# A change to a kernel

A Trainium2 kernel in raw Bass. Each change is traced through the code before it is run; then its result is given, and at the end why.

## The inputs

From the reference program:

~~~python
D_MODEL = 1024
BATCH = 1
SEQ = 1024
DEPTH = 1
DEC_BATCH = 1
DEC_SEQ = 64
PAST_LEN = 512
CHUNK = 64
D_A = 512
D_B = 512
CONV_A = 31
CONV_B = 3
D_FF = 2816
CONV_F = 3
D_IN = 2 * D_A + 3 * D_B + 2 * D_MODEL
RMS_EPS = 1e-6
LN_EPS = 1e-5
kernel_name = "gated_parallel_conv_streaming_encoder"
_drawn_inputs = setup_inputs
def setup_inputs(seed: int = 0) -> dict:
    key = jax.random.key(seed)
    ks = jax.random.split(key, 24)
    f32 = jnp.float32
    nrm = lambda k, shape, s: jax.random.normal(k, shape, f32) * s
    return {
        "x_prompt": nrm(ks[0], (BATCH, SEQ, D_MODEL), 1.0),
        "x_sample": nrm(ks[1], (DEC_BATCH, DEC_SEQ, D_MODEL), 1.0),
        "cache_conv_a": nrm(ks[2], (DEPTH, DEC_BATCH, CONV_A - 1, D_A), 0.5),
        "cache_conv_b": nrm(ks[3], (DEPTH, DEC_BATCH, CONV_B - 1, D_B), 0.5),
        "cache_ffn_conv": nrm(ks[4], (DEPTH, DEC_BATCH, CONV_F - 1, D_FF), 0.5),
        "norm1_g": 1.0 + nrm(ks[5], (DEPTH, D_MODEL), 0.02),
        "w_in": nrm(ks[6], (DEPTH, D_MODEL, D_IN), D_MODEL ** -0.5),
        "b_gate": nrm(ks[7], (DEPTH, 2 * D_MODEL), 0.02),
        "dw_a": nrm(ks[8], (DEPTH, CONV_A, D_A), CONV_A ** -0.5),
        "b_dw_a": nrm(ks[9], (DEPTH, D_A), 0.02),
        "ln_a_g": 1.0 + nrm(ks[10], (DEPTH, D_A), 0.02),
        "ln_a_b": nrm(ks[11], (DEPTH, D_A), 0.02),
        "w_a_out": nrm(ks[12], (DEPTH, D_A, D_MODEL), D_A ** -0.5),
        "dw_b": nrm(ks[13], (DEPTH, CONV_B, D_B), CONV_B ** -0.5),
        "w_b_out": nrm(ks[14], (DEPTH, D_B, D_MODEL), D_B ** -0.5),
        "w_o": nrm(ks[15], (DEPTH, D_MODEL, D_MODEL), D_MODEL ** -0.5),
        "norm2_g": 1.0 + nrm(ks[16], (DEPTH, D_MODEL), 0.02),
        "w_up": nrm(ks[17], (DEPTH, D_MODEL, 2 * D_FF), D_MODEL ** -0.5),
        "dw_f": nrm(ks[18], (DEPTH, CONV_F, D_FF), CONV_F ** -0.5),
        "w_down": nrm(ks[19], (DEPTH, D_FF, D_MODEL), D_FF ** -0.5),
        "final_g": 1.0 + nrm(ks[20], (D_MODEL,), 0.02),
    }
def setup_inputs(seed=0):
    import zlib
    import numpy as np
    out = dict(_drawn_inputs(seed))
    spreads = {}
    factors = {'b_gate': 8.0,
     'b_dw_a': 4.783,
     'ln_a_g': 7.39,
     'ln_a_b': 8.0,
     'norm2_g': 2.858,
     'final_g': 8.677,
     'cache_conv_b': 3.299}
    for name, (base, spread) in spreads.items():
        noise = np.random.default_rng([zlib.crc32(name.encode()), seed]).standard_normal(out[name].shape)
        drawn = base * np.exp(spread * noise) if base else spread * noise
        out[name] = __import__('jax').numpy.asarray(drawn.astype(out[name].dtype))
    for name, factor in factors.items():
        out[name] = (out[name] * factor).astype(out[name].dtype)
    return out
~~~

## The kernel

This version passes the check below. Parts that the changes do not touch are left out, as marked.

~~~python
from contextlib import ExitStack
import concourse.bass as bass
from concourse import mybir
F32 = mybir.dt.float32
F32R = mybir.dt.float32r
ALU = mybir.AluOpType
ACT = mybir.ActivationFunctionType
P = 128
CHUNKS = 3
def streaming_encoder(nc: bass.Bass, ins, outs):
    D = ins["x_prompt"].shape[2]
    NP = ins["x_prompt"].shape[1]
    NS = ins["x_sample"].shape[1]
    TAPS_A, DA = ins["dw_a"].shape[1:]
    TAPS_B, DB = ins["dw_b"].shape[1:]
    TAPS_F, DF = ins["dw_f"].shape[1:]
    RMS_EPS, LN_EPS = 1e-6, 1e-5
    KD, KA, KB, KF = D // P, DA // P, DB // P, DF // P
    HA, H = TAPS_A - 1, TAPS_B - 1
    assert TAPS_F == TAPS_B == 3 and KA == KB == 4 and KD == 8 and KF % 2 == 0
    P0 = 2 * H
    S0 = P0 + NP
    W = S0 + NS
    CW = W // CHUNKS
    assert CW * CHUNKS == W and CW % 2 == 0 and CW <= 512
    UW = 2 * HA + NP + NS
    CVW = UW - HA
    US = 2 * HA + NP
    CS = HA + NP
    TILES = [(0, r, P, P0 + r) for r in range(0, NP, P)] + [(1, 0, NS, S0)]
    NT = len(TILES)
    SW = NT * P
    T3 = NT // CHUNKS
    CUTS = [P0] + [P0 + T3 * P * c for c in range(1, CHUNKS)] + [W]
# ... lines 35 to 40 left out
    N_WO = N_P2 + 2 * KD
    N_F = N_WO + KD
    G = KF // 2
    X_A, Y_A = 0, NT // 2
    X_B, Y_B = X_A + KA, Y_A + KA
    X_P1, Y_P1 = X_B + 3 * KB // 2, Y_B + 3 * KB // 2
    X_P2, Y_P2 = X_P1 + KD, Y_P1 + KD
# ... lines 48 to 54 stand in the diff
    S_LNR = S_VAR + 1
    S_XT = S_LNR + 2
    S_STATE = S_XT + NT
    S_MS = S_STATE + 1
# ... lines 59 to 64 stand in the diff
        [("dw_a", TAPS_A * KA), ("b_dw_a", KA)],
        [("cache_conv_a", HA * KA), ("cache_conv_b", H * KB)],
# ... lines 67 to 71 left out
        pack_rows.append(sum(r for _, r in pack))
        assert pack_rows[-1] <= P and n % 2 == 0
        for name, rows in pack:
# ... lines 75 to 79 left out
    def place(name, shape, dtype, offset=None):
        size = 4
        for s in shape[1:]:
            size *= s
        if offset is None:
            offset = at[0]
            at[0] += -(-size // 64) * 64
            assert at[0] <= nc.sbuf_usable_end
# ... lines 88 to 120 stand in the diff
    EB = EA + CVW
    EC = EB + SW
# ... lines 123 to 126 left out
    stream = res[:, :].rearrange("p (c n) -> p c n", c=KD)
    x_slot = [xr[:, s * D:(s + 1) * D] for s in range(3)]
# ... lines 129 to 135 stand in the diff
    ST_B = 2 * HA * KA
    ST_F = ST_B + 2 * H * KB
    def every(ap, first, count, step, k):
        return ap[:, first:first + count * step].rearrange("p (r c) -> p r c", c=step)[:, :, bass.ds(k, 1)]
# ... lines 140 to 148 stand in the diff
        x_in = [sem(f"x_in{s}") for s in range(3)]
        xr_in = [sem(f"xr_in{s}") for s in range(2)]
        params_in, g1_in, gf_in = sem("params_in"), sem("g1_in"), sem("gf_in")
        w_in = [sem("w_in0"), sem("w_in1")]
        wd_in = sem("wd_in")
        stored = sem("stored")
# ... lines 155 to 161 stand in the diff
        warm = sem("warm")
        ss_done, sq_done, silu_done, state_done = sem("ss_done"), sem("sq_done"), sem("silu_done"), sem("state_done")
        xhat_done, hist_done, u_part, tap_done = sem("xhat_done"), sem("hist_done"), sem("u_part"), sem("tap_done")
        b_step, ln_step, prod_done, stat_step = sem("b_step"), sem("ln_step"), sem("prod_done"), sem("stat_step")
        f_step, y_done = sem("f_step"), sem("y_done")
        wo_part, added_part = sem("wo_part"), sem("added_part")
        value_part, ac_part, qhi_part, qlo_part = sem("value_part"), sem("ac_part"), sem("qhi_part"), sem("qlo_part")
        last_added = sem("last_added")
        def last_wo(c):
            return (wo_part, c + 1) if c < CHUNKS - 1 else (unit_done, N_F)
        def last_wo_added(c):
# ... lines 173 to 178 stand in the diff
        def bank(b):
            return b[:, :, 0:CW]
# ... lines 181 to 186 left out
        def output_banks(t):
            b, first_bank = OUT_BANKS[t]
            return b[0:TILES[t][2], first_bank:first_bank + 2, :].rearrange("p b n -> p (b n)")
# ... lines 190 to 193 left out
        w_up_cols = ins["w_up"].rearrange("l (k p) c -> p (l k) c", p=P)
# ... lines 195 to 203 left out
        def _(sp):
# ... lines 205 to 210 left out
            def load(src, c, n0, per=0, i=0, first=False):
                s, k = n0 % 2, src.shape[1]
                if not first:
                    n = n0 + per * i
                    sp.wait_ge(wlo_done, n - 1)
                sp.dma_start(w_raw[:, s, 0:k * P].rearrange("p (k c) -> p k c", k=k),
                             src[:, :, bass.ds(c, P)]).then_inc(w_in[s], 16)
# ... lines 218 to 226 left out
            for k, pack in enumerate(PACKS):
                r = 0
                for name, rows in pack:
                    src = ins[name]
                    dims = " ".join("abcd"[:len(src.shape) - 1])
                    src = src.rearrange(f"{dims} (k p) -> ({dims} k) p", p=P)
# ... lines 233 to 242 left out
            for n0, gate, proj in ((N_P1, GB, w_b_cols), (N_P2, GA, w_a_cols)):
                with sp.Fori(1, KD // 2 + 1) as i:
                    load(w_in_cols, gate - 2 * P + 2 * P * i, n0 - 4, 4, i)
                    load(w_in_cols, gate - P + 2 * P * i, n0 - 3, 4, i)
                    load(proj, 2 * P * i - 2 * P, n0 - 2, 4, i)
                    load(proj, 2 * P * i - P, n0 - 1, 4, i)
# ... lines 249 to 263 stand in the diff
            for s, group in enumerate(("p", "s")):
                sp.dma_start(outs[f"new_conv_a_{group}"].rearrange("l b r (c p) -> (l b r c) p", p=P),
# ... lines 266 to 277 left out
        def _(pool):
# ... lines 279 to 302 left out
            pool.wait_ge(qlo_done, KB + 2 * KA)
            pool.memset(stream[:, :, 0:P0], 0.0).then_inc(pads_done, 1)
            pool.wait_ge(s_full, S_XT + NT - SKIP)
# ... lines 306 to 311 stand in the diff
                                   ALU.mult, ALU.add).then_inc(mean_done, 1)
# ... lines 313 to 316 left out
        def _(pe):
            def products(dst, w_at, a, cols, k, first, last):
                hi, lo = a
# ... lines 320 to 330 stand in the diff
                start = cols[0] - (c * CW if cuts is None else cuts[c])
# ... lines 332 to 348 stand in the diff
                    if c < len(hooks) and hooks[c]:
                        hooks[c]()
            def turn_params():
                pe.wait_ge(params_in, 16 * sum(len(p) for p in PACKS))
                pe.wait_ge(s_out, S_COLS)
                for k, rows in enumerate(pack_rows):
                    last = pe.transpose(S[:, 0, pack_at[k]:pack_at[k] + rows], packs[0:rows, k, :],
                                        ident[0:rows, 0:rows])
                last.then_inc(s_full, 1)
            def turn_input(t):
                rows = TILES[t][2]
                pe.wait_ge(xhat_done, t + 1)
                b, first_bank, free = (Y, 1, y_out) if t % 2 else (S, 0, s_out)
                if t >= 2:
                    pe.wait_ge(free, t // 2)
                for k in range(KD):
                    last = pe.transpose(b[:, first_bank + k // 4, (k % 4) * P:(k % 4) * P + rows],
# ... lines 366 to 376 left out
                def before(k):
                    if k == 0:
                        turned(need[c])
                    for t in turns.get((n, c, k), ()):
                        turn_input(t)
# ... lines 382 to 480 left out
            def ffn_in(c):
                return lambda k: pe.wait_ge(hlo_done, KD + KD * c + k + 1)
            def rms_columns():
# ... lines 484 to 486 left out
            def rms_row(part):
                def run():
                    if part == 0:
                        pe.wait_ge(stat_step, KD + 2)
# ... lines 491 to 520 stand in the diff
            pe.wait_ge(f_step, F_STEPS * (KF - 1) + 1)
            pe.wait_ge(s_out, S_FST)
            pe.transpose(S[0:2 * H * KF, 0, 0:P], state[:, ST_F:], ident[:, :]).then_inc(s_full, 1)
            def turn_output(t):
                _, _, rows, c0 = TILES[t]
# ... lines 526 to 531 left out
                for k in range(KD):
# ... lines 533 to 535 left out
                    pe.wait_ge(last_added, added)
# ... lines 537 to 544 stand in the diff
                    if (c, m) in TURN_BEFORE:
                        turn_output(TURN_BEFORE.index((c, m)))
                    j = c * KD + m
                    if j >= LAST_BANKS:
                        pe.wait_ge(last_added, j - LAST_BANKS + 1)
                    elif j < CHUNKS:
# ... lines 551 to 557 stand in the diff
        @block.scalar
        def _(act):
            act.wait_ge(const_done, 3)
            act.activation(state_rows[:, 0, 0:NT], half, ACT.Square).then_inc(warm, 1)
# ... lines 562 to 725 left out
            act.activation(state_rows[0:HA * KA, 0:2, :].rearrange("p a n -> p (a n)"), S[0:HA * KA, 0, 0:2 * P],
                           ACT.Copy).then_inc(state_done, 1)
# ... lines 728 to 789 stand in the diff
                if t >= XHAT:
# ... lines 791 to 794 left out
            def input_lo(t):
                _, _, rows, c0 = TILES[t]
# ... lines 797 to 872 left out
                def conv(a, b, done):
                    out = v_row[:, a:b]
                    dve.tensor_scalar(out, bw_in[:, a - H:b - H], col("dw_b", c), None, ALU.mult).then_inc(b_step, 1)
                    for k in range(1, TAPS_B):
                        dve.wait_ge(b_step, done + k)
                        dve.scalar_tensor_tensor(out, bw_in[:, a - H + k:b - H + k], col("dw_b", k * KB + c), out,
                                                 ALU.mult, ALU.add).then_inc(b_step, 1)
# ... lines 880 to 988 left out
            def add_residual(i, u):
                bk, out = ((X, x_out), (Y, y_out))[u]
# ... lines 991 to 998 left out
            with dve.Fori(0, KD // 2 - 1) as i:
                for u in range(2):
                    split_lo(N_WO + 2 + u, 2, i)
# ... lines 1002 to 1008 stand in the diff
                part = slice(c * CW, (c + 1) * CW)
                dve.wait_ge(*last_wo(c))
                dve.tensor_tensor(stream[:, KD - 1, part], Y[:, c, 0:CW], stream[:, KD - 1, part],
                                  ALU.add).then_inc(last_wo_added(c)[0], 1)
                for k in range(KD):
# ... lines 1014 to 1033 stand in the diff
                    dve.scalar_tensor_tensor(out, src, col("dw_f", k * KF + f), out,
                                             ALU.mult, ALU.add).then_inc(f_step, 1)
            def conv(f, k):
                if k:
                    dve.wait_ge(f_step, F_STEPS * f + 1 + k)
                conv_tap(f, k, P0, W)
# ... lines 1040 to 1046 stand in the diff
                    conv_tap(f, small, S0, S0 + H)
# ... lines 1048 to 1113 stand in the diff
            dve.wait_ge(f_step, F_STEPS * KF)
            for c in range(CHUNKS):
                part = slice(CUTS[c], CUTS[c + 1])
# ... lines 1117 to 1123 stand in the diff
                dve.scalar_tensor_tensor(out_rows[0:rows, t, :], output_banks(t), rs[0:rows, t:t + 1],
                                         gf_row[0:rows, :], ALU.mult, ALU.mult).then_inc(y_done, 1)
            dve.wait_ge(gf_in, 16)
            for c in range(CHUNKS):
# ... lines 1128 to 1137 stand in the diff
                final_norm(t)
_INS = ["x_prompt", "x_sample", "cache_conv_a", "cache_conv_b", "cache_ffn_conv", "norm1_g", "w_in", "b_gate",
# ... lines 1140 to 1143 left out
def kernel(**inputs):
# ... lines 1145 to 1154 left out
        depth, batch, rows, width = inputs[f"cache_{name}"].shape
        shapes[f"new_{name}_p"] = (depth, inputs["x_prompt"].shape[0], rows, width)
        shapes[f"new_{name}_s"] = (depth, batch, rows, width)
    ins = {n: nc.dram_tensor(f"in_{n}", arrays[f"in_{n}"].shape, F32, kind="ExternalInput").ap() for n in _INS}
# ... lines 1159 to 1162 left out
~~~

## The check

Each version is built for the chip and then run in the instruction-level simulator with its race detector on. The run must end, and the outputs must be finite and agree with the reference within bounds. A version can fail by a data race, a semaphore race, a deadlock, NaN or inf, wrong values, a read of memory that it has not written, or a refusal by the build. The simulator fills memory that was never written with NaN and refuses most reads of bytes that still belong to an earlier tile.

## Change 1, to the kernel above

~~~diff
--- before.py
+++ after.py
@@ -48,7 +48,7 @@
     X_WO, Y_WO = X_P2 + KD, Y_P2 + KD
     X_F0, Y_F0 = X_WO + KD // 2, Y_WO + KD // 2
     X_F1, Y_F1 = X_F0 + 2, Y_F0 + 2
-    X_DL = X_F1 + 6 * (G - 1)
+    X_DL = X_F1 + 2 * (G - 1)
     S_COLS = (NT + 1) // 2
     S_MEAN = S_COLS + 1
     S_VAR = S_MEAN + 2
@@ -59,6 +59,15 @@
     S_R2 = S_MS + 1
     S_FST = S_R2 + 2
     S_END = S_FST + 1
+    HN, MH, MW = (W - P0) // 2, KD // 2, KD // 2 * P
+    assert 2 * HN == W - P0 and HN % 4 == 0 and HN // 2 >= 256 and 2 * MW == D
+    M1, M2, M3, M4, M5, M6, M7 = range(7)
+    DOWN = [(m, j) for m in range(MH) for j in (M5, M1, M6, M2, M7, M3, M4)]
+    ND = len(DOWN)
+    RING = [CHUNKS + 1, 2 * CHUNKS, CHUNKS - 1, 0]
+    assert CHUNKS == 3 and ND % len(RING) == 0
+    R0 = 512 - HN // 2
+    assert R0 >= P0
     SKIP = (NT + 1) // 2
     Q_F = KB + 2 * KA
     PACKS = [
@@ -88,33 +97,27 @@
         return nc.alloc_sbuf_tensor_at(name, shape, dtype, offset=offset), offset
     h_hi, h_at = place("h_hi", [P, KD, W], F32R)
     h_lo, _ = place("h_lo", [P, KD, W], F32R)
-    q_hi, _ = place("q_hi", [P, KA, W], F32R)
-    q_lo, _ = place("q_lo", [P, KA, W], F32R)
-    mid, mid_at = place("mid", [P, KD * W], F32)
-    res, _ = place("res", [P, KD * W], F32)
-    w_raw, _ = place("w_raw", [P, 2, KD * P], F32)
-    w_hi, _ = place("w_hi", [P, 2, KD * P], F32R)
-    w_lo, _ = place("w_lo", [P, 2, KD * P], F32R)
-    t0, _ = place("t0", [P, W], F32)
-    t1, _ = place("t1", [P, W], F32)
-    xr, _ = place("xr", [P, 3 * D], F32)
     cols, _ = place("cols", [P, NC], F32)
     ident, _ = place("ident", [P, P], F32)
     ones, _ = place("ones", [P, P], F32)
     state, _ = place("state", [P, 2 * H * (KB + KF) + 2 * HA * KA], F32)
     state_rows, _ = place("state_rows", [P, 4, P], F32)
     stats, _ = place("stats", [P, 64], F32)
+    q_hi, q_at = place("q_hi", [P, KA, W], F32R)
+    q_lo, _ = place("q_lo", [P, KA, W], F32R)
+    mid, mid_at = place("mid", [P, KD * W], F32)
+    res, _ = place("res", [P, KD * W], F32)
+    w_raw, w_raw_at = place("w_raw", [P, 2, KD * P], F32)
+    w_hi, _ = place("w_hi", [P, 2, KD * P], F32R)
+    w_lo, w_lo_at = place("w_lo", [P, 2, KD * P], F32R)
+    t0, _ = place("t0", [P, W], F32)
+    t1, _ = place("t1", [P, W], F32)
+    xr, _ = place("xr", [P, 3 * D], F32)
     U_AT = KD * W - KA * UW
     u_in = mid[:, U_AT:].rearrange("p (c n) -> p c n", c=KA)
     merged = mid[:, :].rearrange("p (c n) -> p c n", c=KD)
     XHAT = 4
     assert XHAT * D <= U_AT
-    wd_raw = mid[:, 0:2 * D]
-    wd_hi, _ = place("wd_hi", [P, 2, D], F32R, mid_at + 4 * 2 * D)
-    wd_lo, _ = place("wd_lo", [P, 2, D], F32R, mid_at + 4 * 4 * D)
-    rb2 = mid[:, 6 * D:6 * D + W]
-    gf_row = mid[:, 6 * D + SW:7 * D + SW]
-    assert 7 * D + SW <= KD * W
     out_rows, _ = place("out_rows", [P, NT, D], F32, h_at)
     cv = res[:, 0:KA * CVW].rearrange("p (c n) -> p c n", c=KA)
     EA = KA * CVW
@@ -129,7 +132,45 @@
     sq = [xr[:, 0:CVW], xr[:, SW:SW + CVW]]
     diag = xr[:, SW:2 * SW]
     sq2 = xr[:, 0:SW]
-    sl, ac = xr[:, 0:W], xr[:, W:2 * W]
+    here = [q_at]
+    def stack(name, shape, dtype, over=None):
+        size = 4
+        for n in shape[1:]:
+            size *= n
+        offset = here[0]
+        if over is None:
+            here[0] += -(-size // 32) * 32
+            assert here[0] <= nc.sbuf_usable_end
+        else:
+            offset = over
+        return nc.alloc_sbuf_tensor_at(name, shape, dtype, offset=offset), offset
+    qk, qk_at = stack("qk", [P, 2, W], F32)
+    qk_lo, _ = stack("qk_lo", [P, 2, W], F32R, qk_at)
+    qt, qt_at = stack("qt", [P, 3, HN], F32)
+    qt_lo, _ = stack("qt_lo", [P, 3, HN], F32R, qt_at)
+    qb_hi, qb_at = stack("qb_hi", [P, 7, HN], F32R)
+    sum7, _ = stack("sum7", [P, MH, HN], F32)
+    wk, wk_at = stack("wk", [P, 4, MW], F32)
+    wk_lo, _ = stack("wk_lo", [P, 4, MW], F32R, wk_at)
+    ws, ws_at = stack("ws", [P, 3, MW], F32)
+    ws_lo, _ = stack("ws_lo", [P, 3, MW], F32R, ws_at)
+    wb_hi, wb_at = stack("wb_hi", [P, 7, MW], F32R)
+    assert here[0] <= mid_at + 4 * KD * W
+    wf_lo, _ = stack("wf_lo", [P, 2, KD * P], F32R, w_raw_at)
+    here[0] = w_lo_at
+    tf0, _ = stack("tf0", [P, W], F32)
+    tf1, _ = stack("tf1", [P, W], F32)
+    rb2_t, _ = stack("rb2", [P, W], F32)
+    sum1, _ = stack("sum1", [P, MH, HN], F32)
+    sum6, _ = stack("sum6", [P, MH, HN], F32)
+    qf_hi, _ = stack("qf_hi", [P, 2, W], F32R, qk_at)
+    qf_lo, _ = stack("qf_lo", [P, 2, W], F32R, qb_at)
+    ac_t, _ = stack("ac", [P, W], F32, qt_at)
+    wd_hi, _ = stack("wd_hi", [P, 2, D], F32R, wb_at)
+    gf_t, _ = stack("gf_row", [P, D], F32, ws_at)
+    sq_out, _ = stack("sq_out", [P, D], F32, h_at + 4 * NT * D)
+    rb2, sl, ac, gf_row = rb2_t[:, :], tf1[:, :], ac_t[:, :], gf_t[:, :]
+    wd_raw = wk[:, :, :].rearrange("p b c -> p (b c)")
     ss, ms, rs = stats[:, 0:NT], stats[:, NT:2 * NT], stats[:, 2 * NT:3 * NT]
     m9, r9 = stats[:, 3 * NT:4 * NT], stats[:, 4 * NT:5 * NT]
     half = stats[:, 5 * NT:6 * NT]
@@ -140,9 +181,8 @@
     def col(name, k):
         return cols[:, bass.ds(C[name] + k, 1)]
     with ExitStack() as ctx:
-        X = ctx.enter_context(nc.psum_tensor("X", [P, CHUNKS, 512], F32))
-        Y = ctx.enter_context(nc.psum_tensor("Y", [P, CHUNKS, 512], F32))
-        S = ctx.enter_context(nc.psum_tensor("S", [P, 2, 512], F32))
+        XYS = ctx.enter_context(nc.psum_tensor("XYS", [P, 2 * CHUNKS + 2, 512], F32))
+        X, Y, S = XYS[:, 0:CHUNKS, :], XYS[:, CHUNKS:2 * CHUNKS, :], XYS[:, 2 * CHUNKS:, :]
         S_flat = S[:, :, :].rearrange("p b n -> p (b n)")
         def sem(name):
             return ctx.enter_context(nc.semaphore(name))
@@ -155,7 +195,9 @@
         x_out, y_out, s_out = sem("x_out"), sem("y_out"), sem("s_out")
         unit_done, down_done, s_full, xt_done = sem("unit_done"), sem("down_done"), sem("s_full"), sem("xt_done")
         whi_done, wlo_done = sem("whi_done"), sem("wlo_done")
-        wdhi_done, wdlo_done = sem("wdhi_done"), sem("wdlo_done")
+        wdhi_done, wdlo_done, ws_done = sem("wdhi_done"), sem("wdlo_done"), sem("ws_done")
+        qt_done, qbhi_done, qblo_done = sem("qt_done"), sem("qbhi_done"), sem("qblo_done")
+        sums_zero, down_added, block_done = sem("sums_zero"), sem("down_added"), sem("block_done")
         hhi_done, hlo_done = sem("hhi_done"), sem("hlo_done")
         qhi_done, qlo_done = sem("qhi_done"), sem("qlo_done")
         const_done, mean_done, rs_done, pads_done = sem("const_done"), sem("mean_done"), sem("rs_done"), sem("pads_done")
@@ -173,6 +215,7 @@
             return (added_part, c + 1) if c < CHUNKS - 1 else (y_out, Y_F0)
         LAST_BANKS = 4
         TURN_BEFORE = [(1, 1), (1, 3), (1, 7), (2, 1), (2, 4), (2, 6)]
+        JOIN_AFTER = [(0, 2), (0, 5)]
         NORM_AFTER = [(1, 4), (1, 6), (2, 2), (2, 4)]
         def rows3(ap):
             return ap.rearrange("p (c n) -> p c n", c=CHUNKS)
@@ -249,15 +292,31 @@
             with sp.Fori(0, KD // 2) as i:
                 load(w_o_cols, 2 * P * i, N_WO, 2, i)
                 load(w_o_cols, 2 * P * i + P, N_WO + 1, 2, i)
-            with sp.Fori(0, G) as i:
-                load(w_up_cols, 2 * P * i, N_F, 4, i)
-                load(w_up_cols, DF + 2 * P * i, N_F + 1, 4, i)
-                load(w_up_cols, 2 * P * i + P, N_F + 2, 4, i)
-                load(w_up_cols, DF + 2 * P * i + P, N_F + 3, 4, i)
-                sp.wait_ge(hlo_done, KD)
+            def load_up(c, n0, i=0, in_place=True):
+                s = n0 % 2
+                if in_place:
+                    sp.wait_ge(unit_done, n0 - 1 + 4 * i)
+                else:
+                    sp.wait_ge(wlo_done, n0 - 1)
+                sp.dma_start(w_raw[:, s, :].rearrange("p (k c) -> p k c", k=KD),
+                             w_up_cols[:, :, bass.ds(c, P)]).then_inc(w_in[s], 16)
+            def load_down(i):
                 sp.dma_start(wd_raw.rearrange("p (k c) -> p k c", k=2),
                              w_down_rows[bass.ds(i, 1), :, :, :].rearrange("g p k c -> p (g k) c")
                              ).then_inc(wd_in, 16)
+            load_up(0, N_F, in_place=False)
+            load_up(DF, N_F + 1, in_place=False)
+            load_up(P, N_F + 2)
+            sp.wait_ge(hlo_done, KD)
+            load_down(0)
+            load_up(DF + P, N_F + 3)
+            with sp.Fori(1, G) as i:
+                load_up(2 * P * i, N_F, i)
+                load_up(DF + 2 * P * i, N_F + 1, i)
+                load_up(2 * P * i + P, N_F + 2, i)
+                sp.wait_ge(down_done, ND * i)
+                load_down(i)
+                load_up(DF + 2 * P * i + P, N_F + 3, i)
             sp.dma_start(gf_row, ins["final_g"].rearrange("(a d) -> a d", a=1).to_broadcast([P, D])).then_inc(gf_in, 16)
             n_out = 0
             sp.wait_ge(s_out, S_STATE + 1)
@@ -306,6 +365,11 @@
             pool.memset(sq2, 0.0).then_inc(stat_step, 1)
             pool.wait_ge(s_out, S_MS + 1)
             pool.tensor_tensor(r9, m9, half, ALU.pow).then_inc(rs_done, 1)
+            pool.wait_ge(hlo_done, KD)
+            pool.memset(sum7[:, :, :], 0.0).then_inc(sums_zero, 1)
+            pool.wait_ge(s_out, S_R2 + 2)
+            for total in (sum1, sum6):
+                pool.memset(total[:, :, :], 0.0).then_inc(sums_zero, 1)
             for t, (_, _, rows, _) in enumerate(TILES):
                 pool.wait_ge(ss_done, NT + t + 1)
                 pool.tensor_scalar(ms[0:rows, t:t + 1], ss[0:rows, t:t + 1], 1.0 / D, RMS_EPS,
@@ -320,11 +384,11 @@
                 for p, (w, act) in enumerate(((w_at[0], hi), (w_at[0], lo), (w_at[1], hi))):
                     done = pe.matmul(dst, w, act[:, k, cols[0]:cols[1]], start=(first and p == 0), stop=(last and p == 2))
                 return done
-            def unit_weights(slot, k):
-                return w_hi[:, slot, k * P:(k + 1) * P], w_lo[:, slot, k * P:(k + 1) * P]
+            def unit_weights(slot, k, lo=w_lo):
+                return w_hi[:, slot, k * P:(k + 1) * P], lo[:, slot, k * P:(k + 1) * P]
             def third(c):
                 return (P0 if c == 0 else c * CW), (c + 1) * CW
-            def chunk(b, c, slot, k_tiles, hi, lo, before=None, cuts=None, pads=False):
+            def chunk(b, c, slot, k_tiles, hi, lo, before=None, cuts=None, pads=False, w_low=w_lo):
                 cols = third(c) if cuts is None else (cuts[c], cuts[c + 1])
                 if pads:
                     cols = (c * CW, cols[1])
@@ -332,17 +396,18 @@
                 for k in range(k_tiles):
                     if before:
                         before(k)
-                    last = products(b[:, c, start:start + cols[1] - cols[0]], unit_weights(slot, k), (hi, lo), cols, k,
-                                    k == 0, k == k_tiles - 1)
+                    last = products(b[:, c, start:start + cols[1] - cols[0]], unit_weights(slot, k, w_low), (hi, lo),
+                                    cols, k, k == 0, k == k_tiles - 1)
                 return last
-            def unit(n0, per, i, free, uses, k_tiles, hi, lo, hooks=(), before=None, part=None, cuts=None):
+            def unit(n0, per, i, free, uses, k_tiles, hi, lo, hooks=(), before=None, part=None, cuts=None, w_low=w_lo,
+                     order=range(CHUNKS)):
                 slot = n0 % 2
                 b = (X, Y)[slot]
                 pe.wait_ge(wlo_done, n0 + 1 + per * i)
                 pe.wait_ge(free, uses)
-                for c in range(CHUNKS):
-                    last = chunk(b, c, slot, k_tiles, hi, lo, before and before(c), cuts)
-                    if c == CHUNKS - 1:
+                for c in order:
+                    last = chunk(b, c, slot, k_tiles, hi, lo, before and before(c), cuts, w_low=w_low)
+                    if c == order[-1]:
                         last.then_inc(unit_done, 1)
                     elif part:
                         last.then_inc(part, 1)
@@ -491,30 +556,47 @@
                     pe.wait_ge(s_out, S_R2 + part)
                     row_of(diag, part)()
                 return run
-            unit(N_F, 0, 0, x_out, X_F0, KD, h_hi, h_lo, (None, None, rms_columns), before=ffn_in)
-            unit(N_F + 1, 0, 0, y_out, Y_F0, KD, h_hi, h_lo, (rms_row(0), rms_row(1)))
-            unit(N_F + 2, 0, 0, x_out, X_F0 + 1, KD, h_hi, h_lo)
-            unit(N_F + 3, 0, 0, y_out, Y_F0 + 1, KD, h_hi, h_lo)
+            unit(N_F, 0, 0, x_out, X_F0, KD, h_hi, h_lo, (None, None, rms_columns), before=ffn_in, w_low=wf_lo)
+            unit(N_F + 1, 0, 0, y_out, Y_F0, KD, h_hi, h_lo, (rms_row(0), rms_row(1)), w_low=wf_lo)
+            unit(N_F + 2, 0, 0, x_out, X_F0 + 1, KD, h_hi, h_lo, w_low=wf_lo)
+            unit(N_F + 3, 0, 0, y_out, Y_F0 + 1, KD, h_hi, h_lo, w_low=wf_lo)
             def down_weights(k, m):
-                return wd_hi[:, k, m * P:(m + 1) * P], wd_lo[:, k, m * P:(m + 1) * P]
+                return wd_hi[:, k, m * P:(m + 1) * P], wk_lo[:, 2 * k + m // MH, m % MH * P:(m % MH + 1) * P]
+            W_AT = {M1: (wk_lo, 0, 0), M7: (wk_lo, 1, 1), M2: (wk_lo, 2, 2), M4: (wk_lo, 3, 3),
+                    M5: (ws_lo, 0, 4), M6: (ws_lo, 1, 5), M3: (ws_lo, 2, 6)}
+            Q_AT = {M1: (qk_lo, 0, P0, 0), M7: (qk_lo, 0, P0 + HN, 1), M2: (qk_lo, 1, P0, 2), M3: (qk_lo, 1, P0 + HN, 3),
+                    M5: (qt_lo, 0, 0, 4), M6: (qt_lo, 1, 0, 5), M4: (qt_lo, 2, 0, 6)}
+            def block_product(idx, m, j):
+                w_low, w_k, w_h = W_AT[j]
+                q_low, q_k, q_0, q_h = Q_AT[j]
+                rows = slice(m * P, (m + 1) * P)
+                for c in range(2):
+                    a, b = c * HN // 2, (c + 1) * HN // 2
+                    dst = XYS[:, RING[idx % len(RING)] + c, R0:512]
+                    pe.matmul(dst, wb_hi[:, w_h, rows], qb_hi[:, q_h, a:b], start=True, stop=False)
+                    pe.matmul(dst, wb_hi[:, w_h, rows], q_low[:, q_k, q_0 + a:q_0 + b], start=False, stop=False)
+                    last = pe.matmul(dst, w_low[:, w_k, rows], qb_hi[:, q_h, a:b], start=False, stop=True)
+                last.then_inc(down_done, 1)
             def down(group, x_use, y_use):
-                pe.wait_ge(wdlo_done, group + 1)
-                pe.wait_ge(qlo_done, KB + 2 * KA + 2 * group + 2)
-                for m in range(KD):
-                    b, free, uses = ((Y, y_out, y_use), (X, x_out, x_use))[m % 2]
-                    pe.wait_ge(free, uses + m // 2)
-                    for c in range(CHUNKS):
-                        for k in range(2):
-                            last = products(b[:, c, third(c)[0] - c * CW:CW], down_weights(k, m), (q_hi, q_lo),
-                                            third(c), k, k == 0, k == 1)
-                    last.then_inc(down_done, 1)
+                pe.wait_ge(wdlo_done, 2 * group + 2)
+                pe.wait_ge(qblo_done, 4 * group + 4)
+                pe.wait_ge(y_out, y_use)
+                pe.wait_ge(s_out, S_R2 + 2)
+                for idx, (m, j) in enumerate(DOWN):
+                    if idx == 2:
+                        pe.wait_ge(x_out, x_use)
+                    if idx >= len(RING):
+                        pe.wait_ge(down_added, ND * group + idx - len(RING) + 1)
+                    block_product(idx, m, j)
             def ffn_units(i, **value_unit):
-                xb, yb = X_F1 - 6 + 6 * i, Y_F1 - 6 + 6 * i
-                unit(N_F, 4, i, x_out, xb, KD, h_hi, h_lo)
+                xb, yb = X_F1 - 2 + 2 * i, Y_F1 - 2 + 2 * i
+                unit(N_F, 4, i, x_out, xb, KD, h_hi, h_lo, w_low=wf_lo)
                 down(i - 1, xb + 1, yb)
-                unit(N_F + 1, 4, i, y_out, yb + 4, KD, h_hi, h_lo)
-                unit(N_F + 2, 4, i, x_out, xb + 5, KD, h_hi, h_lo)
-                unit(N_F + 3, 4, i, y_out, yb + 5, KD, h_hi, h_lo, **value_unit)
+                pe.wait_ge(down_added, ND * i - 3)
+                unit(N_F + 1, 4, i, y_out, yb, KD, h_hi, h_lo, w_low=wf_lo, order=(1, 2, 0),
+                     before=lambda c: (lambda k: pe.wait_ge(down_added, ND * i)) if c == 0 else None)
+                unit(N_F + 2, 4, i, x_out, xb + 1, KD, h_hi, h_lo, w_low=wf_lo)
+                unit(N_F + 3, 4, i, y_out, yb + 1, KD, h_hi, h_lo, w_low=wf_lo, **value_unit)
             with pe.Fori(1, G - 1) as i:
                 ffn_units(i)
             ffn_units(G - 1, part=value_part, cuts=CUTS)
@@ -537,8 +619,8 @@
                     last = pe.transpose(b[0:rows, first_bank + k // 4, (k % 4) * P:(k % 4 + 1) * P],
                                         stream[:, k, c0:c0 + rows], ident[:, :])
                 last.then_inc(xt_done, 1)
-            pe.wait_ge(wdlo_done, G)
-            pe.wait_ge(qlo_done, Q_F + 2 * G - 1)
+            pe.wait_ge(wdlo_done, 2 * (G - 1) + 1)
+            pe.wait_ge(qlo_done, Q_F + 1)
             for c in range(CHUNKS):
                 pe.wait_ge(qlo_part, c + 1)
                 for m in range(KD):
@@ -551,7 +633,7 @@
                         pe.wait_ge(x_out, X_DL)
                     for k in range(2):
                         last = products((X, Y)[j % LAST_BANKS // CHUNKS][:, j % LAST_BANKS % CHUNKS, 0:CUT_LEN[c]],
-                                        down_weights(k, m), (q_hi, q_lo), (CUTS[c], CUTS[c + 1]), k, k == 0, k == 1)
+                                        down_weights(k, m), (qf_hi, qf_lo), (CUTS[c], CUTS[c + 1]), k, k == 0, k == 1)
                     last.then_inc(down_done, 1)
             for t in range(NT - T3, NT):
                 turn_output(t)
@@ -728,62 +810,79 @@
             act.activation(state_rows[0:2 * H * KB, 2, :], S[0:2 * H * KB, 0, 2 * P:3 * P], ACT.Copy).then_inc(s_out, 1)
             def silu(f):
                 act.wait_ge(f_step, F_STEPS * f + F_STEPS - 1)
-                act.activation(sl, t1[:, :], ACT.Silu).then_inc(silu_done, 1)
-            def ffn_hi(f, u, out, use):
-                act.wait_ge(out, use)
-                act.activation(q_hi[:, u, :], ac, ACT.Copy).then_inc(qhi_done, 1)
-            def split_down(g):
-                act.wait_ge(wd_in, 16 * g + 16)
-                act.wait_ge(down_done, KD * g)
+                act.activation(sl, tf1[:, :], ACT.Silu).then_inc(silu_done, 1)
+            def ffn_hi(use):
+                act.wait_ge(y_out, use)
+                act.activation(qf_hi[:, 0, :], ac, ACT.Copy).then_inc(qhi_done, 1)
+            def split_down():
+                act.wait_ge(wd_in, 16 * G)
+                act.wait_ge(down_done, ND * (G - 1))
                 act.activation(wd_hi[:, :, :].rearrange("p k c -> p (k c)"), wd_raw, ACT.Copy).then_inc(wdhi_done, 1)
+            def down_blocks_hi(g):
+                act.wait_ge(ws_done, 4 * g + 4)
+                act.activation(wb_hi[:, 0:4, :], wk[:, :, :], ACT.Copy).then_inc(wdhi_done, 1)
+                act.activation(wb_hi[:, 4:7, :], ws[:, :, :], ACT.Copy).then_inc(wdhi_done, 1)
+            def value_hi(g, u, use):
+                act.wait_ge(y_out, use)
+                if u == 0:
+                    act.activation(qb_hi[:, 0, :], qk[:, 0, P0:P0 + HN], ACT.Copy).then_inc(qbhi_done, 1)
+                    act.wait_ge(qt_done, 4 * g + 1)
+                    act.activation(qb_hi[:, 4, :], qt[:, 0, :], ACT.Copy).then_inc(qbhi_done, 1)
+                else:
+                    act.activation(qb_hi[:, 2:4, :].rearrange("p b n -> p (b n)"), qk[:, 1, P0:W],
+                                   ACT.Copy).then_inc(qbhi_done, 1)
+                    act.wait_ge(qt_done, 4 * g + 2)
+                    act.activation(qb_hi[:, 1, :], qk[:, 0, P0 + HN:W], ACT.Copy).then_inc(qbhi_done, 1)
+                    act.wait_ge(qt_done, 4 * g + 4)
+                    act.activation(qb_hi[:, 5:7, :], qt[:, 1:3, :], ACT.Copy).then_inc(qbhi_done, 1)
             split_hi(N_F + 2)
             copy_row(rb2, S_R2, 0, 1.0, W)
             copy_row(rb2, S_R2, 1, 1.0, W)
             silu(0)
+            value_hi(0, 0, Y_F0 + 1)
             split_hi(N_F + 3)
-            split_down(0)
-            ffn_hi(0, 0, y_out, Y_F0 + 1)
+            down_blocks_hi(0)
             split_hi(N_F + 4)
             silu(1)
+            value_hi(0, 1, Y_F0 + 2)
             split_hi(N_F + 5)
-            ffn_hi(1, 1, y_out, Y_F0 + 2)
             with act.Fori(1, G - 1) as i:
-                yb = Y_F1 - 6 + 6 * i
+                yb = Y_F1 - 2 + 2 * i
                 split_hi(N_F + 2, 4, i)
                 silu(2 * i)
+                value_hi(i, 0, yb + 1)
                 split_hi(N_F + 3, 4, i)
-                split_down(i)
-                ffn_hi(2 * i, 0, y_out, yb + 5)
+                act.wait_ge(down_done, ND * i)
+                down_blocks_hi(i)
                 split_hi(N_F + 4, 4, i)
                 silu(2 * i + 1)
+                value_hi(i, 1, yb + 2)
                 split_hi(N_F + 5, 4, i)
-                ffn_hi(2 * i + 1, 1, y_out, yb + 6)
             i = G - 1
-            yb = Y_F1 - 6 + 6 * i
             split_hi(N_F + 2, 4, i)
             silu(2 * i)
+            split_down()
+            ffn_hi(Y_F1 - 1 + 2 * i)
             split_hi(N_F + 3, 4, i)
-            split_down(i)
-            ffn_hi(2 * i, 0, y_out, yb + 5)
             silu(2 * i + 1)
             for c in range(CHUNKS):
                 act.wait_ge(ac_part, c + 1)
-                act.activation(q_hi[:, 1, CUTS[c]:CUTS[c + 1]], ac[:, CUTS[c]:CUTS[c + 1]], ACT.Copy).then_inc(qhi_part, 1)
+                act.activation(qf_hi[:, 1, CUTS[c]:CUTS[c + 1]], ac[:, CUTS[c]:CUTS[c + 1]], ACT.Copy).then_inc(qhi_part, 1)
             act.wait_ge(s_full, S_FST + 1 - SKIP)
             act.activation(state_rows[0:2 * H * KF, 3, :], S[0:2 * H * KF, 0, 0:P], ACT.Copy).then_inc(s_out, 1)
             for t, (_, _, rows, _) in enumerate(TILES):
                 act.wait_ge(xt_done, NT + t + 1)
                 act.wait_ge(ss_done, NT + t)
-                act.activation(t0[0:rows, 0:D], output_banks(t), ACT.Square,
+                act.activation(sq_out[0:rows, :], output_banks(t), ACT.Square,
                                accum_out=ss[0:rows, t:t + 1]).then_inc(ss_done, 1)
         @block.vector
         def _(dve):
             def sub(out, full, hi, done):
                 dve.tensor_tensor(out, full, hi.bitcast(F32), ALU.subtract).then_inc(done, 1)
-            def split_lo(n0, per=0, i=0, k_tiles=KD):
+            def split_lo(n0, per=0, i=0, k_tiles=KD, lo=w_lo):
                 s, n = n0 % 2, k_tiles * P
                 dve.wait_ge(whi_done, n0 + 1 + per * i)
-                sub(w_lo[:, s, 0:n], w_raw[:, s, 0:n], w_hi[:, s, 0:n], wlo_done)
+                sub(lo[:, s, 0:n], w_raw[:, s, 0:n], w_hi[:, s, 0:n], wlo_done)
             def normalise(t):
                 rows = TILES[t][2]
                 dve.wait_ge(rs_done, t + 1)
@@ -1002,7 +1101,7 @@
                     add_residual(i, u)
                     add_squares(i, u)
             i = KD // 2 - 1
-            split_lo(N_WO + 2, 2, i)
+            split_lo(N_WO + 2, 2, i, lo=wf_lo)
             add_residual(i, 0)
             add_squares(i, 0)
             for c in range(CHUNKS):
@@ -1014,20 +1113,23 @@
                     dve.wait_ge(hhi_done, NT + KD + c * KD + k + 1)
                     dve.scalar_tensor_tensor(h_lo[:, k, part], stream[:, k, part], col("norm2_g", k),
                                              h_hi[:, k, part].bitcast(F32), ALU.mult, ALU.subtract).then_inc(hlo_done, 1)
-            split_lo(N_WO + 3, 2, i)
+            split_lo(N_WO + 3, 2, i, lo=wf_lo)
             add_squares(i, 1)
             moments(S_MS, D, RMS_EPS)
             diagonals(stat_step, NT + 2)
-            def gate(f, n, use):
+            dve.tensor_tensor(stream[:, 0:MH, P0 + HN:W], stream[:, 0:MH, P0 + HN:W], stream[:, MH:KD, P0 + HN:W],
+                              ALU.subtract).then_inc(block_done, 1)
+            def gate(f, n):
                 dve.wait_ge(unit_done, n + 1)
-                dve.tensor_tensor(rows3(t0[:, :]), bank(X), rows3(rb2), ALU.mult).then_inc(x_out, 1)
+                dve.tensor_tensor(rows3(tf0[:, :]), bank(X), rows3(rb2), ALU.mult).then_inc(x_out, 1)
+            def keep_state(f, use):
                 dve.wait_ge(x_out, use + 1)
                 for s, c0 in enumerate((P0 + NP - H, W - H)):
                     st = dve.tensor_copy(every(state, ST_F + s * H * KF, H, KF, f),
-                                         t0[:, c0:c0 + H].rearrange("p (r a) -> p r a", a=1))
+                                         tf0[:, c0:c0 + H].rearrange("p (r a) -> p r a", a=1))
                 st.then_inc(f_step, 1)
             def conv_tap(f, k, a, b):
-                out, src = t1[:, a:b], t0[:, a - H + k:b - H + k]
+                out, src = tf1[:, a:b], tf0[:, a - H + k:b - H + k]
                 if k == 0:
                     dve.tensor_scalar(out, src, col("dw_f", f), None, ALU.mult).then_inc(f_step, 1)
                 else:
@@ -1040,7 +1142,7 @@
                 if k < TAPS_F - 1:
                     return
                 dve.wait_ge(f_step, F_STEPS * f + 1 + TAPS_F)
-                dve.tensor_copy(t0[:, S0 - H:S0].rearrange("p (r a) -> p r a", a=1),
+                dve.tensor_copy(tf0[:, S0 - H:S0].rearrange("p (r a) -> p r a", a=1),
                                 every(cols, C["cache_ffn_conv"], H, KF, f)).then_inc(f_step, 1)
                 for small in range(TAPS_F):
                     dve.wait_ge(f_step, F_STEPS * f + 2 + TAPS_F + small)
@@ -1048,66 +1150,111 @@
             def scale_silu(f):
                 dve.wait_ge(silu_done, KA + 1 + f)
                 dve.tensor_tensor(sl, sl, rb2, ALU.mult).then_inc(f_step, 1)
-            def value(f, n):
+            def value(f, n, dst):
                 dve.wait_ge(f_step, F_STEPS * f + F_STEPS)
                 dve.wait_ge(unit_done, n + 1)
-                dve.tensor_tensor(rows3(ac), bank(Y), rows3(sl), ALU.mult).then_inc(y_out, 1)
-            def ffn_lo(f, u):
-                dve.wait_ge(qhi_done, Q_F + f + 1)
-                sub(q_lo[:, u, :], ac, q_hi[:, u, :], qlo_done)
-            def split_down(g):
-                dve.wait_ge(wdhi_done, g + 1)
-                sub(wd_lo[:, :, :].rearrange("p k c -> p (k c)"), wd_raw,
+                dve.tensor_tensor(rows3(dst), bank(Y), rows3(sl), ALU.mult).then_inc(y_out, 1)
+            def ffn_lo():
+                dve.wait_ge(qhi_done, Q_F + 1)
+                sub(qf_lo[:, 0, :], ac, qf_hi[:, 0, :], qlo_done)
+            def split_down():
+                dve.wait_ge(wdhi_done, 2 * (G - 1) + 1)
+                sub(wk_lo[:, :, :].rearrange("p b c -> p (b c)"), wd_raw,
                     wd_hi[:, :, :].rearrange("p k c -> p (k c)"), wdlo_done)
-            def add_down(g, m):
-                bk, out = ((Y, y_out), (X, x_out))[m % 2]
-                dve.wait_ge(down_done, KD * g + m + 1)
-                x = rows3(stream[:, m, :])
-                dve.tensor_tensor(x, bank(bk), x, ALU.add).then_inc(out, 1)
-            split_lo(N_F + 2)
-            dve.wait_ge(s_out, S_R2 + 2)
-            gate(0, N_F, X_F0)
-            for k in range(TAPS_F):
-                conv(0, k)
-            split_lo(N_F + 3)
-            scale_silu(0)
-            value(0, N_F + 1)
-            split_down(0)
-            ffn_lo(0, 0)
-            split_lo(N_F + 4)
-            gate(1, N_F + 2, X_F0 + 1)
-            for k in range(TAPS_F):
-                conv(1, k)
-            split_lo(N_F + 5)
-            scale_silu(1)
-            value(1, N_F + 3)
-            ffn_lo(1, 1)
-            def ffn_group(i, last=False):
-                xb = X_F1 - 6 + 6 * i
-                gate(2 * i, N_F + 4 * i, xb)
-                split_lo(N_F + 2, 4, i)
-                conv(2 * i, 0)
-                for m in range(KD):
-                    add_down(i - 1, m)
-                    if m + 1 < TAPS_F:
-                        conv(2 * i, m + 1)
-                    if m == 4:
-                        scale_silu(2 * i)
-                split_lo(N_F + 3, 4, i)
-                split_down(i)
-                value(2 * i, N_F + 1 + 4 * i)
-                ffn_lo(2 * i, 0)
-                if not last:
-                    split_lo(N_F + 4, 4, i)
-                gate(2 * i + 1, N_F + 2 + 4 * i, xb + 5)
+            B11, B12, B21, B22 = (qk[:, k, P0 + n * HN:P0 + (n + 1) * HN] for k in range(2) for n in range(2))
+            T1, T2, T4, T3 = qt[:, 0, :], qt[:, 1, :], qt[:, 2, :], B12
+            A11, A21, A12, A22 = (wk[:, n, :] for n in range(4))
+            S1, S2, S4, S3 = ws[:, 0, :], ws[:, 1, :], ws[:, 2, :], A21
+            def down_sums(g):
+                dve.wait_ge(wd_in, 16 * g + 16)
+                dve.tensor_tensor(S1, A21, A22, ALU.add).then_inc(ws_done, 1)
+                dve.tensor_tensor(S3, A11, A21, ALU.subtract).then_inc(ws_done, 1)
+                dve.wait_ge(ws_done, 4 * g + 1)
+                dve.tensor_tensor(S2, S1, A11, ALU.subtract).then_inc(ws_done, 1)
+                dve.wait_ge(ws_done, 4 * g + 3)
+                dve.tensor_tensor(S4, A12, S2, ALU.subtract).then_inc(ws_done, 1)
+            def down_blocks_lo(g):
+                dve.wait_ge(wdhi_done, 2 * g + 1)
+                sub(wk_lo[:, :, :], wk[:, :, :], wb_hi[:, 0:4, :], wdlo_done)
+                dve.wait_ge(wdhi_done, 2 * g + 2)
+                sub(ws_lo[:, :, :], ws[:, :, :], wb_hi[:, 4:7, :], wdlo_done)
+            def first_sum(g, use):
+                dve.wait_ge(y_out, use)
+                dve.tensor_tensor(T1, B12, B11, ALU.subtract).then_inc(qt_done, 1)
+            def first_sum_lo(g):
+                dve.wait_ge(qbhi_done, 5 * g + 2)
+                sub(qt_lo[:, 0, :], T1, qb_hi[:, 4, :], qblo_done)
+            def other_sums(g, use):
+                dve.wait_ge(y_out, use)
+                dve.tensor_tensor(T3, B22, B12, ALU.subtract).then_inc(qt_done, 1)
+                dve.wait_ge(qt_done, 4 * g + 2)
+                dve.tensor_tensor(T2, T3, B11, ALU.add).then_inc(qt_done, 1)
+                dve.wait_ge(qt_done, 4 * g + 3)
+                dve.tensor_tensor(T4, B21, T2, ALU.subtract).then_inc(qt_done, 1)
+            def values_lo(g):
+                dve.wait_ge(qbhi_done, 5 * g + 4)
+                dve.wait_ge(qt_done, 4 * g + 4)
+                sub(qk_lo[:, 1, P0:W], qk[:, 1, P0:W], qb_hi[:, 2:4, :].rearrange("p b n -> p (b n)"), qblo_done)
+                sub(qk_lo[:, 0, P0:W], qk[:, 0, P0:W], qb_hi[:, 0:2, :].rearrange("p b n -> p (b n)"), qblo_done)
+                dve.wait_ge(qbhi_done, 5 * g + 5)
+                sub(qt_lo[:, 1:3, :], qt[:, 1:3, :], qb_hi[:, 5:7, :], qblo_done)
+            C11, C12 = stream[:, 0:MH, P0:P0 + HN], stream[:, 0:MH, P0 + HN:W]
+            C21, C22 = stream[:, MH:KD, P0:P0 + HN], stream[:, MH:KD, P0 + HN:W]
+            ADDED_TO = {M1: sum1, M2: C11, M3: C12, M4: C21, M5: C22, M6: sum6, M7: sum7}
+            def add_blocks(g):
+                for idx, (m, j) in enumerate(DOWN):
+                    dve.wait_ge(down_done, ND * g + idx + 1)
+                    x = ADDED_TO[j][:, m, :].rearrange("p (c n) -> p c n", c=2)
+                    b = RING[idx % len(RING)]
+                    dve.tensor_tensor(x, XYS[:, b:b + 2, R0:512], x, ALU.add).then_inc(down_added, 1)
+            def join(x, y, after):
+                dve.wait_ge(block_done, after)
+                dve.tensor_tensor(x, x, y, ALU.add).then_inc(block_done, 1)
+            def ffn_group(i, first=False, last=False):
+                xb, yb = X_F1 - 2 + 2 * i, Y_F1 - 2 + 2 * i
+                gate(2 * i, N_F + 4 * i)
+                if not first:
+                    add_blocks(i - 1)
+                split_lo(N_F + 2, 4, i, lo=wf_lo)
+                keep_state(2 * i, xb)
+                for k in range(TAPS_F):
+                    conv(2 * i, k)
+                scale_silu(2 * i)
+                if last:
+                    dve.wait_ge(down_added, ND * (G - 1))
+                    join(sum6[:, :, :], sum1[:, :, :], 2)
+                    join(C11, sum1[:, :, :], 2)
+                value(2 * i, N_F + 1 + 4 * i, ac if last else qk[:, 0, :])
+                if last:
+                    split_down()
+                    ffn_lo()
+                    split_lo(N_F + 3, 4, i, lo=wf_lo)
+                    join(sum7[:, :, :], sum6[:, :, :], 3)
+                    join(C12, C22, 2)
+                    join(C21, sum7[:, :, :], 5)
+                else:
+                    first_sum(i, yb + 1)
+                    down_sums(i)
+                    first_sum_lo(i)
+                    split_lo(N_F + 3, 4, i, lo=wf_lo)
+                    down_blocks_lo(i)
+                gate(2 * i + 1, N_F + 2 + 4 * i)
+                keep_state(2 * i + 1, xb + 1)
                 for k in range(TAPS_F):
                     conv(2 * i + 1, k)
                 if not last:
-                    split_lo(N_F + 5, 4, i)
+                    split_lo(N_F + 4, 4, i, lo=wf_lo)
                 scale_silu(2 * i + 1)
                 if not last:
-                    value(2 * i + 1, N_F + 3 + 4 * i)
-                    ffn_lo(2 * i + 1, 1)
+                    value(2 * i + 1, N_F + 3 + 4 * i, qk[:, 1, :])
+                    other_sums(i, yb + 2)
+                    values_lo(i)
+                    split_lo(N_F + 5, 4, i, lo=wf_lo)
+            dve.wait_ge(s_out, S_R2 + 2)
+            dve.memset(tf1[:, 0:P0], 0.0).then_inc(block_done, 1)
+            ffn_group(0, first=True)
+            dve.wait_ge(sums_zero, 3)
+            dve.wait_ge(block_done, 2)
             with dve.Fori(1, G - 1) as i:
                 ffn_group(i)
             ffn_group(G - 1, last=True)
@@ -1117,7 +1264,7 @@
                 dve.wait_ge(*((value_part, c + 1) if c < CHUNKS - 1 else (unit_done, N_F + 4 * G)))
                 dve.tensor_tensor(ac[:, part], Y[:, c, 0:CUT_LEN[c]], sl[:, part], ALU.mult).then_inc(ac_part, 1)
                 dve.wait_ge(qhi_part, c + 1)
-                sub(q_lo[:, 1, part], ac[:, part], q_hi[:, 1, part], qlo_part)
+                sub(qf_lo[:, 1, part], ac[:, part], qf_hi[:, 1, part], qlo_part)
             def final_norm(t):
                 rows = TILES[t][2]
                 dve.wait_ge(rs_done, NT + 2 + t + 1)
@@ -1128,10 +1275,15 @@
                 part = slice(CUTS[c], CUTS[c + 1])
                 for m in range(KD):
                     j = c * KD + m
-                    dve.wait_ge(down_done, KD * (G - 1) + j + 1)
+                    dve.wait_ge(down_done, ND * (G - 1) + j + 1)
                     dve.tensor_tensor(stream[:, m, part],
                                       (X, Y)[j % LAST_BANKS // CHUNKS][:, j % LAST_BANKS % CHUNKS, 0:CUT_LEN[c]],
                                       stream[:, m, part], ALU.add).then_inc(last_added, 1)
+                    if (c, m) in JOIN_AFTER:
+                        dve.wait_ge(last_added, j + 1)
+                        n = JOIN_AFTER.index((c, m))
+                        join((C12, C22)[n], (sum6, sum7)[n][:, :, :], 6 + n)
+                        dve.wait_ge(block_done, 8 + n)
                     if (c, m) in NORM_AFTER:
                         final_norm(NORM_AFTER.index((c, m)))
             for t in range(len(NORM_AFTER), NT):
~~~

### Trace

1. The diff, in order.
 - Constants: X_DL, HN, MW, DOWN, RING, R0. W=1092, P0=4, HN=544, MH=4, MW=512, G=11, ND=28, RING=[4,6,2,0], R0=240.
 - SBUF: small tensors move up. `stack` overlays qk, qt, qb_hi, sum7, wk, ws and wb_hi on q and mid; wf_lo on w_raw; tf0, tf1, rb2, sum1 and sum6 from w_lo on. sq_out goes past out_rows.
 - PSUM: X, Y, S become views of XYS (8 banks).
 - New semaphores: ws_done, qt_done, qbhi_done, qblo_done, sums_zero, down_added, block_done.
 - SP: load_up, load_down. Pool: three memsets. PE: wf_lo operands, seven-product `down`, unit order (1,2,0). ACT and DVE: block sums, splits, joins.

2. Space. The first stack is 8736+6528+15232+8704+8192+6144+14336 = 67872 bytes, against 34944+34944 = 69888. The second is 3×4384+2×8704 = 30560 from w_lo_at, where the old tail was 8192+2×4416+12288 = 29312. It ends 1248 bytes later than the passing layout. The base and NC are in left-out lines, so the total cannot be formed. Taking about 430 columns and a zero base gives about 228100 of 229376 raw bytes. A refusal stays possible but is not shown.

3. Is the algebra right? wk[0..3] hold A11, A21, A12, A22 (row block k, output half m//4). S1=A21+A22, S3=A11-A21 (over A21), S2=S1-A11, S4=A12-S2. T1=B12-B11, T3=B22-B12 (over B12), T2=T3+B11, T4=B21-T2. W_AT and Q_AT pair M1=A11·B11, M2=A12·B21, M3=S4·B22, M4=A22·T4, M5=S1·T1, M6=S2·T2, M7=S3·T3, with matching hi indices. Wanted: C11=M1+M2, C12=M1+M6+M5+M3, C21=M1+M6+M7+M4, C22=M1+M6+M7+M5. The residual is pre-adjusted by C12-=C22. The joins then do sum6+=sum1, C11+=sum1, sum7+=sum6, C12+=C22, C21+=sum7, and later C12+=sum6, C22+=sum7. The residual R22 cancels in C12. Every formula holds.

4. Join counts: subtract 1, memset 2, then 3, 4, 5, 6, 7 in group 10. The late joins wait 6 and 7, produce 8 and 9, and DVE waits for each. Could a last-group add fall between C12+=C22 and the late join wrongly? Those adds only add their own term to each place. JOIN_AFTER lies in chunk 0 (columns 4 to 388), while C12 starts at 548, in chunk 1. PE turns output only after later `last_added` counts, so the joins precede the read.

5. PSUM ring. idx 0 writes banks 4,5; idx 1 writes 6,7; idx 2 writes 2,3; idx 3 writes 0,1. Before idx 0, `pe.wait_ge(y_out, y_use)` frees Y and `s_out` frees S. Before idx 2, `pe.wait_ge(x_out, x_use)` with xb+1 covers this group's gate. From idx 4, `down_added` reaches ND*group+idx-3, the add of idx-4. After it, wait 28i-3: adds 0 to 24 are done, and 24 was the last on banks 4,5. Unit N_F+1 writes Y banks 4,5 first, then bank 3 after 28i, when idx 26 (banks 2,3) is read. No bank is shared by two engines. Columns 240 to 511 fit, and by the Trainium skill's PSUM page `start` clears bits over the whole bank; only one accumulation group is open in a bank at once.

6. Unit counters. x_out now gets two increments per group; xb=X_F1-2+2i gives X_F1 at i=1 and X_F1+18 at i=10. After 22 gates it is X_F0+22=X_F1+20=X_DL. y_out likewise, except that the last group adds only one. down_done is 28 per group; the last group continues at ND*(G-1)+j+1.

7. In-place weights. wf_lo shares w_raw. Can a load overwrite what PE reads? `sp.wait_ge(unit_done, n0 - 1 + 4 * i)` means unit n-2, the same slot, has finished. The two first loads wait on wlo_done, since earlier units read w_lo. The WO tail splits for N_F and N_F+1 already use `lo=wf_lo`, matching PE.

8. In-place q and down blocks, group g. ACT's qbhi order is B11, T1, B21/B22, T3, T2/T4. DVE turns T1 into lo after 5g+2. qk goes to lo after 5g+4 and qt_done 4g+4, so T4's reading of B21 and T2's of B11 precede it. T3 over B12 follows T1's read on DVE; ACT reads that half only after qt_done 4g+2. S2 and S4 wait for 4g+1 and 4g+3, and these counts come from one engine in order. The lo counts are 4 and 2 per group, equal to PE's qblo 4g+4 and wdlo 2g+2. The next writers follow unit N_F+1, which PE issues after `down`, or wait down_done ND*i.

9. Other overlays. sum7 is cleared after hlo_done 8, when q and merged have been consumed. sum1 and sum6 are cleared after S_R2+2, when PE has read diag in xr. DVE waits sums_zero 3 before the first add. rb2 and tf0 cover w_lo and t0; their first writes follow the rms rows, issued after the WO units. tf1[:,0:4] is zeroed once. SiLU in place on tf1: scale_silu waits for silu_done, and the next convolution follows a wait on y_out. ac over qt, wd_hi over wb_hi and gf_row over ws all follow down_done 280. sq_out sits at 36864 to 40960 inside h, idle by then.

10. Could the queues close a cycle? In a middle trip SP loads N_F+2 after unit N_F, and load_down after PE's `down`. That needs down_added, which DVE supplies directly after `gate`, before any split. ACT's value_hi needs DVE's value, which needs unit N_F+1, whose lo was made in the trip before. down_blocks_hi needs ws_done, which DVE issues before it waits for wdhi_done. split_hi N_F+4 precedes silu(2i+1), and its load needs unit N_F+2, already fed. In the last trip split_down precedes ffn_hi on ACT, and DVE's value precedes both of its waits. No cycle appears.

11. Weighing: the riskiest new access is PE writing Y0 (bank 3) while idx 26 may still be unread; `pe.wait_ge(down_added, ND * i)` before chunk 0 closes it. The extra 1248 bytes of SBUF remain the main doubt. The forecast is a pass.

Verdict before the run: it passes the check (chance of passing: 77 in 100).

### Result

The version passed the check. It also gave the right result on a Trainium2 chip.

## Why change 1 passed

A near version read memory that it had not written, or went out of bounds:

~~~text
RuntimeError: Attempt to read data for sbuf tensor tf1_81 (id: 38) accessed memory that's potentially conflicting with
  - w_lo_63 (line 95, 
~~~

From that version to this one (the hunks that bear on the fault; 3 others are left out):

~~~diff
--- before.py
+++ after.py
@@ -67,4 +67,6 @@
     RING = [CHUNKS + 1, 2 * CHUNKS, CHUNKS - 1, 0]
     assert CHUNKS == 3 and ND % len(RING) == 0
+    R0 = 512 - HN // 2
+    assert R0 >= P0
     SKIP = (NT + 1) // 2
     Q_F = KB + 2 * KA
@@ -570,5 +573,5 @@
                 for c in range(2):
                     a, b = c * HN // 2, (c + 1) * HN // 2
-                    dst = XYS[:, RING[idx % len(RING)] + c, 0:HN // 2]
+                    dst = XYS[:, RING[idx % len(RING)] + c, R0:512]
                     pe.matmul(dst, wb_hi[:, w_h, rows], qb_hi[:, q_h, a:b], start=True, stop=False)
                     pe.matmul(dst, wb_hi[:, w_h, rows], q_low[:, q_k, q_0 + a:q_0 + b], start=False, stop=False)
@@ -1204,17 +1207,8 @@
                     x = ADDED_TO[j][:, m, :].rearrange("p (c n) -> p c n", c=2)
                     b = RING[idx % len(RING)]
-                    dve.tensor_tensor(x, XYS[:, b:b + 2, 0:HN // 2], x, ALU.add).then_inc(down_added, 1)
-            def join_blocks():
-                def add(x, y, after):
-                    dve.wait_ge(block_done, after)
-                    dve.tensor_tensor(x, x, y, ALU.add).then_inc(block_done, 1)
-                dve.wait_ge(down_added, ND * (G - 1))
-                add(C12, C22, 1)
-                add(C11, sum1[:, :, :], 1)
-                add(sum6[:, :, :], sum1[:, :, :], 1)
-                add(C12, sum6[:, :, :], 4)
-                add(sum7[:, :, :], sum6[:, :, :], 4)
-                add(C21, sum7[:, :, :], 6)
-                add(C22, sum7[:, :, :], 6)
+                    dve.tensor_tensor(x, XYS[:, b:b + 2, R0:512], x, ALU.add).then_inc(down_added, 1)
+            def join(x, y, after):
+                dve.wait_ge(block_done, after)
+                dve.tensor_tensor(x, x, y, ALU.add).then_inc(block_done, 1)
             def ffn_group(i, first=False, last=False):
                 xb, yb = X_F1 - 2 + 2 * i, Y_F1 - 2 + 2 * i
@@ -1227,31 +1221,39 @@
                     conv(2 * i, k)
                 scale_silu(2 * i)
+                if last:
+                    dve.wait_ge(down_added, ND * (G - 1))
+                    join(sum6[:, :, :], sum1[:, :, :], 2)
+                    join(C11, sum1[:, :, :], 2)
                 value(2 * i, N_F + 1 + 4 * i, ac if last else qk[:, 0, :])
-                split_lo(N_F + 3, 4, i, lo=wf_lo)
                 if last:
                     split_down()
                     ffn_lo()
+                    split_lo(N_F + 3, 4, i, lo=wf_lo)
+                    join(sum7[:, :, :], sum6[:, :, :], 3)
+                    join(C12, C22, 2)
+                    join(C21, sum7[:, :, :], 5)
                 else:
                     first_sum(i, yb + 1)
                     down_sums(i)
                     first_sum_lo(i)
+                    split_lo(N_F + 3, 4, i, lo=wf_lo)
                     down_blocks_lo(i)
-                    split_lo(N_F + 4, 4, i, lo=wf_lo)
                 gate(2 * i + 1, N_F + 2 + 4 * i)
                 keep_state(2 * i + 1, xb + 1)
                 for k in range(TAPS_F):
                     conv(2 * i + 1, k)
+                if not last:
+                    split_lo(N_F + 4, 4, i, lo=wf_lo)
                 scale_silu(2 * i + 1)
-                if last:
-                    join_blocks()
-                else:
+                if not last:
                     value(2 * i + 1, N_F + 3 + 4 * i, qk[:, 1, :])
                     other_sums(i, yb + 2)
+                    values_lo(i)
                     split_lo(N_F + 5, 4, i, lo=wf_lo)
-                    values_lo(i)
             dve.wait_ge(s_out, S_R2 + 2)
+            dve.memset(tf1[:, 0:P0], 0.0).then_inc(block_done, 1)
             ffn_group(0, first=True)
             dve.wait_ge(sums_zero, 3)
-            dve.wait_ge(block_done, 1)
+            dve.wait_ge(block_done, 2)
             with dve.Fori(1, G - 1) as i:
                 ffn_group(i)
~~~

SiLU is where it could most easily break: `act.activation(sl, tf1[:, :], ACT.Silu)` reads all 1092 columns of `tf1`, but `conv_tap` writes only from `P0` = 4 on. `tf1` starts 4384 bytes past `w_lo_at`, so columns 0 to 3 lie on bytes of the 8192-byte `w_lo`. `dve.memset(tf1[:, 0:P0], 0.0)` writes them under the new name, after the `S_R2 + 2` wait and before the first convolution. SiLU and the `rb2` scaling keep them zero.

The near version has no such memset. Its message names a read of `tf1` that conflicts with `w_lo`; the reader is likely the first SiLU. The rule comes from the message and the stated check: for most reads, bytes must be written under the tile that reads them.

A second protection lies in the same diff. The near ring wrote `0:HN // 2`, so it put down products into columns 0 to 3 of X's bank 0, which the FFN units skip (`third(0)` starts at `P0`). `gate` multiplies them by `rb2` into `tf0`, and `conv` reads columns 2 and 3 as the zero history. `R0:512` (240 on) leaves them alone. What wrong values that alone would give is not run.

The trace in hindsight. The forecast was right. Step 9 decided it with "tf1[:,0:4] is zeroed once", though it did not say that SiLU reads those columns or that no other line writes them first. Step 5's "Columns 240 to 511 fit" is true (272 columns) but leaves out why the ring must avoid columns 0 to 3. Step 11 put the main risk on bank 3; `pe.wait_ge(down_added, ND * i)` does close that. Step 2's total used a guessed column count and base, and step 4's output order rests partly on the left-out setting of `added`. The result settles the doubts on space, on deadlock and on the 1248 extra bytes.

To carry over. When a buffer is re-placed over older bytes under a new name, compare each full-width read with the column ranges written under that name, halo columns included. When PSUM banks get a second use, check which columns later readers expect to stay untouched.
